# A change to a kernel

A Trainium2 kernel in raw Bass. Each change is traced through the code before it is run; then its result is given, and at the end why.

## The inputs

From the reference program:

~~~python
D_MODEL = 1024
BATCH = 1
SEQ = 512
DEPTH = 1
CHUNK = 64
N_FOX_HEADS = 8
N_SB_HEADS = 8
HEAD_DIM = D_MODEL // (N_FOX_HEADS + N_SB_HEADS)
FOX_WIDTH = N_FOX_HEADS * HEAD_DIM
SB_WIDTH = N_SB_HEADS * HEAD_DIM
MIX_WIDTH = FOX_WIDTH + SB_WIDTH
PROJ_DIM = 3 * FOX_WIDTH + N_FOX_HEADS + 3 * SB_WIDTH
Q_BLOCK = 128
N_EXPERTS = 32
TOP_K = 4
D_FF = D_MODEL
SWIGLU_LIMIT = 7.0
SWIGLU_ALPHA = 1.702
MOE_BLOCK = 128
RMS_EPS = 1e-5
kernel_name = "hymba_fox_stickbreaking_moe_block"
_drawn_inputs = setup_inputs
def setup_inputs(seed: int = 0) -> dict:
    key = jax.random.key(seed)
    ks = jax.random.split(key, 16)
    nrm = jax.random.normal
    L = DEPTH
    x = nrm(ks[0], (BATCH, SEQ, D_MODEL), jnp.float32)
    norm1_g = 1.0 + 0.02 * nrm(ks[1], (L, D_MODEL), jnp.float32)
    w_in = nrm(ks[2], (L, D_MODEL, PROJ_DIM), jnp.float32) * D_MODEL ** -0.5
    b_f = jnp.linspace(1.0, 5.0, N_FOX_HEADS, dtype=jnp.float32)[None, :] + 0.1 * nrm(ks[3], (L, N_FOX_HEADS), jnp.float32)
    g_fox = 1.0 + 0.02 * nrm(ks[4], (L, FOX_WIDTH), jnp.float32)
    g_sb = 1.0 + 0.02 * nrm(ks[5], (L, SB_WIDTH), jnp.float32)
    w_out = nrm(ks[6], (L, MIX_WIDTH, D_MODEL), jnp.float32) * MIX_WIDTH ** -0.5
    norm2_g = 1.0 + 0.02 * nrm(ks[7], (L, D_MODEL), jnp.float32)
    w_router = nrm(ks[8], (L, D_MODEL, N_EXPERTS), jnp.float32) * D_MODEL ** -0.5
    b_router = 0.01 * nrm(ks[9], (L, N_EXPERTS), jnp.float32)
    w1 = nrm(ks[10], (L, N_EXPERTS, D_MODEL, 2 * D_FF), jnp.float32) * D_MODEL ** -0.5
    b1 = 0.01 * nrm(ks[11], (L, N_EXPERTS, 2 * D_FF), jnp.float32)
    w2 = nrm(ks[12], (L, N_EXPERTS, D_FF, D_MODEL), jnp.float32) * D_FF ** -0.5
    b2 = 0.01 * nrm(ks[13], (L, N_EXPERTS, D_MODEL), jnp.float32)
    norm_f_g = 1.0 + 0.02 * nrm(ks[14], (D_MODEL,), jnp.float32)
    return {"x": x, "norm1_g": norm1_g, "w_in": w_in, "b_f": b_f, "g_fox": g_fox,
            "g_sb": g_sb, "w_out": w_out, "norm2_g": norm2_g, "w_router": w_router,
            "b_router": b_router, "w1": w1, "b1": b1, "w2": w2, "b2": b2,
            "norm_f_g": norm_f_g}
def setup_inputs(seed=0):
    import zlib
    import numpy as np
    out = dict(_drawn_inputs(seed))
    spreads = {}
    factors = {'b1': 8.0, 'b2': 8.0, 'norm_f_g': 2.876}
    for name, (base, spread) in spreads.items():
        noise = np.random.default_rng([zlib.crc32(name.encode()), seed]).standard_normal(out[name].shape)
        drawn = base * np.exp(spread * noise) if base else spread * noise
        out[name] = __import__('jax').numpy.asarray(drawn.astype(out[name].dtype))
    for name, factor in factors.items():
        out[name] = (out[name] * factor).astype(out[name].dtype)
    return out
~~~

## The kernel

This version passes the check below. Parts that the changes do not touch are left out, as marked.

~~~python
import concourse.bass as bass
from concourse import mybir
from contextlib import ExitStack
F32 = mybir.dt.float32
F32R = mybir.dt.float32r
BF16 = mybir.dt.bfloat16
I32 = mybir.dt.int32
U32 = mybir.dt.uint32
ACT = mybir.ActivationFunctionType
ALU = mybir.AluOpType
AX = mybir.AxisListType
P = 128
D = 1024
KT = D // P
S = 512
# ... lines 16 to 19 left out
E = 32
TOPK = 4
EPS = 1e-5
LIMIT = 7.0
ALPHA = 1.702
MASKED = -1e30
BANK = 512
# ... lines 27 to 29 left out
STAGES = 4
# ... lines 31 to 33 left out
OVER = S * TOPK // P - 1
ITEMS = E + OVER
TILES = 24
GROUPS = ((0, 1), (2,), (3,))
W_IN_LOADS, W_OUT_LOADS = 12, 4
W_IN_PIECES, W_OUT_PIECES = TILES, KT
MOE0 = W_IN_PIECES + W_OUT_PIECES
OPROJ_PIECES = W_OUT_PIECES
W1P, W2P = 2 * KT, KT
AWAY = float(S)
WIDE = OVER + 1
FIN = (0, 2, 6, 4)
# ... lines 46 to 77 left out
def build(nc, x, norm1_g, w_in, b_f, g_fox, g_sb, w_out, norm2_g, w_router, b_router, w1, b1, w2, b2,
# ... lines 79 to 83 left out
    with ExitStack() as ctx:
        def sb(name, shape, dt=F32):
            return ctx.enter_context(nc.sbuf_tensor(name, shape, dt))
        def sem(name):
            return ctx.enter_context(nc.semaphore(name))
# ... lines 89 to 96 left out
        act_at = nc.sbuf_base - 8 * KT * S
        qk = sb("qk", [P, 16, S])
# ... lines 99 to 108 left out
        before = sb("before", [P, P], BF16)
# ... lines 110 to 114 left out
        wtab = sb("wtab", [P, ITEMS])
# ... lines 116 to 122 left out
        def over(name, shape, dt, at):
            return nc.alloc_sbuf_tensor_at(name, shape, dt, offset=at)[:]
        def in_slot(name, shape, dt, z, first=0):
            return over(name, shape, dt, ring_at + 4 * (z * SLOT + first))
# ... lines 127 to 130 left out
        xT_hi = act_hi[:, 0:D].rearrange("p (k s) -> p k s", k=KT)
        xT_lo = act_lo[:, 0:D].rearrange("p (k s) -> p k s", k=KT)
# ... lines 133 to 139 left out
        sel_raw = in_slot("sel_raw", [P, NH, P], F32, 0)
        pt_hi = in_slot("pt_hi", [P, 2, 13, P], F32R, 0)
        pt_lo = in_slot("pt_lo", [P, 2, 13, P], F32R, 0, 26 * P)
        f_sum = in_slot("f_sum", [P, S], F32, 3, 1024)
        f_neg = in_slot("f_neg", [P, S], F32, 3, 1536)
        av_hi = in_slot("av_hi", [P, 2, 2, BANK], F32R, 4)
        av_lo = in_slot("av_lo", [P, 2, 2, BANK], F32R, 5)
        wf_hi = in_slot("wf_hi", [P, KT, P], F32R, 6)
        g1b = in_slot("g1b", [P, D], F32, 4, 1024)
        wf_lo = in_slot("wf_lo", [P, KT, P], F32R, 6, 1024)
        sqjunk = in_slot("sqjunk", [P, D], F32, 5, 1024)
        fox_hi = in_slot("fox_hi", [P, 4, S], F32R, 4)
        fox_lo = in_slot("fox_lo", [P, 4, S], F32R, 5)
        stick_hi = in_slot("stick_hi", [P, 4, S], F32R, 6)
        stick_lo = in_slot("stick_lo", [P, 4, S], F32R, 7)
        xs_all = in_slot("xs_all", [P, TT, D], F32, 6)
        xs = [xs_all[:, t, :] for t in range(TT)]
        q_hi = over("q_hi", [P, 2, S], F32R, qk_at)
        q_lo = over("q_lo", [P, 2, S], F32R, qk_at + 4096)
        k_hi = over("k_hi", [P, 2, S], F32R, qk_at + 8192)
        k_lo = over("k_lo", [P, 2, S], F32R, qk_at + 12288)
        v_hi = over("v_hi", [P, 2, TT, P], F32R, qk_at + 16384)
        v_lo = over("v_lo", [P, 2, TT, P], F32R, qk_at + 20480)
        vT = over("vT", [P, S], F32, qk_at + 24576)
        c_all = over("c_all", [P, S], F32R, qk_at + 26624)
        sel8 = over("sel8", [P, NH, P], F32R, qk_at + 28672)
        pbuf = over("pbuf", [P, 2, 2, BANK], F32, room_at)
        tri_raw = over("tri_raw", [P, P], F32, room_at)
        one_raw = over("one_raw", [P, P], F32, room_at + 512)
        f_max = over("f_max", [P, S], F32, room_at + 8192)
        bias1 = over("bias1", [P, D], F32R, room_at)
        wdT = over("wdT", [P, S], F32R, room_at + 4096)
        sel1 = over("sel1", [P, P], F32R, room_at + 6144)
        onehot = over("onehot", [P, S], F32R, room_at + 7168)
        sq_sum = [f_sum, f_neg]
        sq_new = f_max
        qk2 = qk[:].rearrange("p (a b) t -> p a (b t)", b=2)
        x2 = [ring[:, 10 * SLOT + t * D:10 * SLOT + (t + 1) * D] for t in range(TT)]
        tn = [qk2[:, i, :] for i in (0, 1, 4, 5)]
        tT = [slot(6 + h).rearrange("p (k t) -> p k t", k=4) for h in range(2)]
# ... lines 180 to 187 stand in the diff
        over_le = qk[:, 5, 0:OVER * E].rearrange("p (i e) -> p i e", e=E)
        over_hit = qk[:, 7, 0:16 * WIDE].rearrange("p (a n) -> p a n", n=WIDE)
        b1raw = slot(9)[:, 0:D]
        b2raw = over("b2raw", [P, D], F32, act_at + 4 * (KT * S + 3 * D))
        b2r = act_hi[:, 3 * D:4 * D]
        dense_all = over("dense_all", [P, D], F32, act_at + 4 * 3 * D)
        dense_k = dense_all[:, 0:512].rearrange("p (a e) -> p a e", e=E)
        dense = dense_all[:, 512:512 + 3 * TT * E].rearrange("p (t r e) -> p t r e", r=3, e=E)
        y_hi = act_hi[:, 2 * D:3 * D]
        y_lo = act_lo[:, 2 * D:3 * D]
        g2b = slot(8)[:, 0:D]
        small = slot(8)[:, D:2 * D]
# ... lines 200 to 205 left out
        rt = qk[:, 12:16, :].rearrange("p a t -> p (a t)")
# ... lines 207 to 209 left out
        oh = part(0, 512).rearrange("p (a e) -> p a e", e=E)
# ... lines 211 to 224 left out
        w_lo = part(916, 16)
        pick = part(952, 256).rearrange("p (a e) -> p a e", e=E)
        none = part(1976, 16)
        eidx = part(1992, OVER)
        zpair = [ctx.enter_context(nc.psum_tensor(f"zpair{i}", [P, 2, BANK], F32)) for i in range(2)]
        bank = [zpair[i // 2][:, i % 2, :] for i in range(4)]
        bank += [ctx.enter_context(nc.psum_tensor(f"bank{i}", [P, BANK], F32))[:] for i in range(4, 8)]
# ... lines 232 to 242 left out
        row1 = cols[:, 76:92]
# ... lines 244 to 271 left out
        r2_ready = sem("r2_ready")
        x2_out, tn_out = sem("x2_out"), sem("tn_out")
        x2_turned, tT_copied, logits_done, x2_gained = (sem(n) for n in ("x2_turned", "tT_copied", "logits_done", "x2_gained"))
# ... lines 275 to 280 stand in the diff
        b2_in, b2_hi, b2_lo = sem("b2_in"), sem("b2_hi"), sem("b2_lo")
        dense_r, dense_mm, wdT_hi, wdT_lo = sem("dense_ready"), sem("dense_mm"), sem("wdT_hi"), sem("wdT_lo")
        last_hi, last_col, last_lo_out, onehot_r = sem("last_hi"), sem("last_col"), sem("last_lo_out"), sem("onehot_ready")
        fin_mm, fin_added = sem("fin_mm"), sem("fin_added")
        gath_zero = sem("gath_zero")
        idx_copied, gathered, x_turned, xT_hi_r, xT_lo_r = (sem(n) for n in ("idx_copied", "gathered", "x_turned", "xT_hi_ready", "xT_lo_ready"))
# ... lines 287 to 297 left out
        def link(eng, name, ins):
            count[name] += 1
            ins.then_inc(steps[name], 1)
# ... lines 301 to 309 left out
        def piece_stage(stage, wo, g):
            if g < TILES:
                return stage[:, g % STAGES, :].rearrange("p (k n) -> p k n", k=KT)
            return stage[:, g % STAGES, :] if g < TILES + 4 else wo[:, g - TILES - 4, :]
# ... lines 314 to 317 left out
        class Run:
            def __init__(self, first, n, base):
                self.first, self.n, self.base = first, n, base
# ... lines 321 to 336 left out
        def _(sp):
# ... lines 338 to 366 left out
            for g in range(4):
                sp.dma_start(b1raw[32 * g:32 * g + 32, :], b1[0][:, g // 2 * D:(g // 2 + 1) * D]).then_inc(bias_in, 16)
# ... lines 369 to 398 left out
                load_w1(0, c, moe_slot(c))
            for c in range(SLOTS):
                if c == 0:
# ... lines 402 to 407 stand in the diff
                load_body(1, 0, c, None if c < 4 else MAIN.freed_first(c - 4))
            with sp.Fori(2, E) as t:
                for c in range(SLOTS):
# ... lines 411 to 419 left out
            n_over = sp.value_load(novi[0:1, 0:1], min_val=0, max_val=OVER)
            with sp.If(n_over > 0):
# ... lines 422 to 432 left out
                with sp.Fori(2, OVER) as t:
# ... lines 434 to 436 left out
                el = expert(OVER - 1)
                for c in range(KT, SLOTS):
                    z = moe_slot((24 * OVER - 8) // 2 + c - KT)
                    k = 2 * (c - KT)
                    sp.wait_ge(*REST.freed(OVER - 1, c - KT))
                    sp.dma_start(slot(z).rearrange("p (k n) -> p k n", k=2),
                                 w2_d[bass.ds(el, 1), k:k + 2].rearrange("e k p n -> p (e k) n")).then_inc(full[z], 16)
            sp.wait_ge(split_lo, MAIN.split(E - 1, W1P + W2P - 1))
# ... lines 445 to 453 left out
        def _(pool):
# ... lines 455 to 464 left out
            def constant(ins):
                made[0] += 1
                ins.then_inc(consts, 1)
# ... lines 468 to 490 left out
            constant(count_up(row1, [[P, TT], [0, TOPK]], -S, 1))
# ... lines 492 to 502 left out
            def gather(i):
                first = isinstance(i, int) and i == 0
                if first:
# ... lines 506 to 512 left out
                nc.gpsimd.indirect_dma_start(out=gath, out_offset=None, in_=tn_d[:, :],
                                             in_offset=bass.IndirectOffsetOnAxis(ap=gtab[:, 0:1] if first else gidx[:, 0:1], axis=0),
                                             bounds_check=bound, oob_is_err=False).then_inc(gathered, 16)
            def scatter(i):
# ... lines 517 to 521 left out
                nc.gpsimd.indirect_dma_start(out=x2_d[:, :], out_offset=bass.IndirectOffsetOnAxis(ap=sidx[:, 0:1], axis=0),
                                             in_=yout, in_offset=None, bounds_check=bound, oob_is_err=False,
                                             compute_op=ALU.add).then_inc(scattered, 16)
                pool.wait_ge(scattered, i * 16 + 16)
                pool.sem_inc(yout_free, 1)
# ... lines 527 to 555 stand in the diff
                link(pool, "pool", ins)
            def summed(x):
                for n in (16, 8, 4, 2, 1):
                    step(nc.gpsimd.tensor_tensor(x[:, :, 0:n], x[:, :, 0:n], x[:, :, n:2 * n], ALU.add))
            step(nc.gpsimd.tensor_tensor(over_oba, oh, oba.unsqueeze(1).to_broadcast([P, 16, E]), ALU.mult))
            summed(over_oba)
            step(nc.gpsimd.tensor_tensor(oba_k, over_oba[:, :, 0], jm, ALU.add))
            pool.sem_inc(over_item, 1)
            pool.wait_ge(over_cmp, 1)
            for c, values in enumerate((row1, w_hi.bitcast(F32), w_lo)):
                nc.gpsimd.tensor_tensor(over_pay[:, :, c, :], over_hit, values.unsqueeze(2).to_broadcast([P, 16, WIDE]), ALU.mult)
            summed(over_le)
            nc.gpsimd.tensor_copy(eidx, over_le[:, :, 0]).then_inc(over_made, 1)
            dk = dense_k.rearrange("p (t k) e -> p t k e", k=TOPK)
            step(nc.gpsimd.tensor_tensor(dense_k, oh, w4.unsqueeze(2).to_broadcast([P, 16, E]), ALU.mult))
            step(nc.gpsimd.tensor_tensor(dk[:, :, 0:2, :], dk[:, :, 0:2, :], dk[:, :, 2:4, :], ALU.add))
            for r in range(3):
                nc.gpsimd.tensor_tensor(dense[:, :, r, :], dk[:, :, 0, :], dk[:, :, 1, :], ALU.add).then_inc(dense_r, 1)
# ... lines 574 to 581 left out
            n_over = pool.value_load(novi[0:1, 0:1], min_val=0, max_val=OVER)
            def last_scatter():
# ... lines 584 to 587 left out
                for part, done, at in ((y_hi.bitcast(F32), scattered, 16 * E), (y_lo.bitcast(F32), last_lo_out, 16)):
                    nc.gpsimd.indirect_dma_start(out=x2_d[:, :], out_offset=bass.IndirectOffsetOnAxis(ap=sidx[:, 0:1], axis=0),
                                                 in_=part, in_offset=None, bounds_check=bound, oob_is_err=False,
                                                 compute_op=ALU.add).then_inc(done, 16)
# ... lines 592 to 604 left out
        def _(act):
            def hi(dst, src, wait_full, wait_used):
# ... lines 607 to 610 left out
                nc.scalar.copy(dst, src).then_inc(split_hi, 1)
# ... lines 612 to 617 left out
            def h_scale(t):
# ... lines 619 to 621 left out
                nc.scalar.activation(rs1[:, t:t + 1], ss1[:, t:t + 1], ACT.Ln, scale=1.0 / D, bias=epsc).then_inc(h_sq, 1)
# ... lines 623 to 640 left out
            def proj_evac(tile):
# ... lines 642 to 644 left out
                if r == 2:
                    if p:
                        act.wait_ge(v_turned, p)
                    nc.scalar.copy(vT[:], b).then_inc(vt_copied, 1)
# ... lines 649 to 653 left out
            def v_evac(p):
# ... lines 655 to 658 left out
                nc.scalar.copy(v_hi[:, p % 2], b.rearrange("p (t d) -> p t d", t=TT)).then_inc(proj_hi, 1)
# ... lines 660 to 680 left out
            def fox_exp(s):
# ... lines 682 to 688 left out
                for m in range(2):
                    ins = nc.scalar.activation(pbuf[:, b, m, 0:n], zpair[b][:, m, 0:n], ACT.Exp,
                                               bias=negmax[:, 2 * b + m:2 * b + m + 1],
                                               accum_out=rsum[:, 2 * b + m:2 * b + m + 1])
                ins.then_inc(p_ready, 1)
# ... lines 694 to 728 left out
            nc.scalar.copy(wf_hi[:].rearrange("p k (g c) -> p k g c", g=4)[:, :, :, 0:NH],
                           wfraw[:].unsqueeze(2).to_broadcast([P, KT, 4, NH])).then_inc(f_split, 1)
# ... lines 731 to 766 left out
            nc.scalar.copy(bias1[:], b1raw).then_inc(bias_hi, 1)
            def turned(j):
                act.wait_ge(x2_turned, j + 1)
                nc.scalar.copy(tT[j % 2][:, :, j // 2 * P:(j // 2 + 1) * P], fbank[j].rearrange("p (k t) -> p k t", k=4)).then_inc(tT_copied, 1)
# ... lines 771 to 773 left out
            def root(t):
                act.wait_ge(x2_sq, t + 1)
                nc.scalar.activation(rs2[:, t:t + 1], ss2[:, t:t + 1], ACT.Ln, scale=1.0 / D, bias=epsc).then_inc(x2_rs, 1)
# ... lines 777 to 782 left out
            def weights_exp(g):
                w = w4[:, TOPK * GROUPS[g][0]:TOPK * (GROUPS[g][-1] + 1)]
# ... lines 785 to 801 left out
            turned(7)
            root(3)
            normal(3)
# ... lines 805 to 812 stand in the diff
                   (full[z], turns) if h == 0 else None, used_at)
            def x_evac(t):
                act.wait_ge(x_turned, t + 1)
                nc.scalar.copy(xT_hi[:, 0:4, :], bank[6][:].rearrange("p (k t) -> p k t", k=4)).then_inc(xT_hi_r, 1)
                nc.scalar.copy(xT_hi[:, 4:8, :], bank[7][:].rearrange("p (k t) -> p k t", k=4)).then_inc(xT_hi_r, 1)
            def a_evac(t):
                act.wait_ge(a_turned, t + 1)
                for h in range(2):
                    nc.scalar.copy(aT_hi[:, 4 * h:4 * h + 4, :], bank[6 + h][:].rearrange("p (k t) -> p k t", k=4)).then_inc(aT_hi_r, 1)
            def gate(t):
                act.wait_ge(clipped, 2 * t + 1)
                wait(act, act_made, t)
                nc.scalar.activation(sig, glu, ACT.Gelu_apprx_sigmoid).then_inc(sig_done, 1)
            def y_evac(t, used_at):
# ... lines 827 to 829 left out
                for h in range(2):
                    ins = nc.scalar.activation(yout[:, h * BANK:(h + 1) * BANK], bank[4 + h][:], ACT.Copy,
                                               scale=wcol[:])
                ins.then_inc(y_ready, 1)
            def run_items(run):
                q0, n, b, T0 = run.first, run.n, run.base, run.turn0
                ub = b - OPROJ_PIECES
                def turns(z, k):
                    return 16 * (loads_before(z) + k)
# ... lines 839 to 854 stand in the diff
                        s = j // 2
# ... lines 856 to 861 stand in the diff
                            a_evac(t - 1)
                        if j == 14 and first and b == MOE0:
                            act.wait_ge(dense_mm, 1)
                            nc.scalar.copy(wdT[0:96, :], bank[4][0:96, :]).then_inc(wdT_hi, 1)
                        if j == 19:
                            gate(t)
                        if j == 21 and not last:
                            x_evac(t + 1)
                body(1, first=True)
# ... lines 871 to 873 left out
                y_evac(q0 + n - 2, ub + 24 * n - 8)
                a_evac(q0 + n - 1)
                for j in range(W2P):
                    c = (24 * n - 8) // 2 + j // 2
                    z = moe_slot(c)
                    hi_moe(j, z, turns(z, T0 + c // SLOTS + 1), ub + 24 * n - 8 + j - STAGES + 1)
                if b != MOE0:
                    y_evac(q0 + n - 1, ub + 24 * n)
# ... lines 882 to 889 left out
            nc.scalar.copy(b2r[0:96, :], b2raw[0:96, :]).then_inc(b2_hi, 1)
            last_high(MAIN.base - OPROJ_PIECES + 24 * E)
            act.wait_ge(over_ready, 1)
            n_over = act.value_load(novi[0:1, 0:1], min_val=0, max_val=OVER)
# ... lines 894 to 896 left out
            for t in range(TT):
# ... lines 898 to 900 left out
                nc.scalar.activation(rs3[:, t:t + 1], ss3[:, t:t + 1], ACT.Sqrt, scale=1.0 / D, bias=epsc).then_inc(fin_rs, 1)
        @block.vector
        def _(dve):
            def chained(ins):
                link(dve, "dve", ins)
            def loose(ins):
                count["dve"] += 1
                ins.then_inc(steps["dve"], 1)
# ... lines 909 to 914 left out
            def h_scaled(t):
                dve.wait_ge(h_rs, t + 1)
                nc.vector.scalar_tensor_tensor(out=xs[t], in0=xs[t], scalar=r1[:, t:t + 1], in1=g1b,
                                               op0=ALU.mult, op1=ALU.mult).then_inc(h_norm, 1)
# ... lines 919 to 935 left out
            def proj_lo_part(tile):
# ... lines 937 to 948 left out
                nc.vector.scalar_tensor_tensor(out=l[:, p % 2, :], in0=b, scalar=1.0 if r else HD ** -0.5,
                                               in1=h[:, p % 2, :].bitcast(F32), op0=ALU.mult, op1=ALU.subtract).then_inc(proj_lo, 1)
            def forget_gate(part):
                if part == 0:
                    dve.wait_ge(f_mm, 1)
                    nc.vector.tensor_scalar(f_sum[:], bank[5], bfc, None, ALU.add).then_inc(f_steps, 1)
                    dve.wait_ge(f_steps, 1)
                    nc.vector.scalar_tensor_tensor(out=f_neg[:], in0=f_sum[:], scalar=-1.0, in1=f_sum[:], op0=ALU.mult, op1=ALU.min).then_inc(f_steps, 1)
# ... lines 957 to 960 left out
                else:
                    nc.vector.tensor_copy(c_all[:], f_sum[:]).then_inc(c_split, 1)
                    dve.wait_ge(c_split, 1)
                    for g in (1, 3):
                        r = slice(32 * g, 32 * g + 32)
                        ins = nc.vector.tensor_tensor(c_all[r, :], f_sum[r, :], c_all[r, :].bitcast(F32), ALU.subtract)
                    ins.then_inc(c_split, 1)
            def sp_cols(i):
                return slice(P * i * (i + 1) // 2, P * (i + 1) * (i + 2) // 2)
            def softplus(s):
# ... lines 971 to 973 left out
                nc.vector.scalar_tensor_tensor(out=l[:, :, 0:n], in0=zpair[s % 2][:, :, 0:n], scalar=0.0,
                                               in1=l[:, :, 0:n], op0=ALU.max, op1=ALU.add).then_inc(sp_raw, 1)
# ... lines 976 to 990 left out
            def fox_max(s):
# ... lines 992 to 996 left out
                nc.vector.tensor_scalar(negmax[:, 2 * b:2 * b + 2], smax, -1.0, None, ALU.mult).then_inc(neg_ready, 1)
            def fox_scale(s):
# ... lines 999 to 1001 left out
                for m in range(2):
                    ins = nc.vector.tensor_scalar(pbuf[:, b, m, 0:n], pbuf[:, b, m, 0:n],
                                                  rinv[:, 2 * b + m:2 * b + m + 1], None, ALU.mult)
                ins.then_inc(ps_ready, 1)
# ... lines 1006 to 1011 left out
            def mix_lo_part(kind, c):
                hi_t, lo_t = (stick_hi, stick_lo) if kind else (fox_hi, fox_lo)
                done = 2 * (4 * (1 - kind) + c)
                for m in range(2):
                    half = slice(64 * m, 64 * m + 64)
                    dve.wait_ge(mix_sq, done + m + 1)
                    nc.vector.scalar_tensor_tensor(out=lo_t[half, c, :], in0=obank[m][half, :],
                                                   scalar=gmix[half, 4 * kind + c:4 * kind + c + 1],
                                                   in1=hi_t[half, c, :].bitcast(F32), op0=ALU.mult, op1=ALU.subtract).then_inc(mix_lo, 1)
                if c:
                    if c > 1:
                        dve.wait_ge(sq_added, 3 * (1 - kind) + c - 1)
                    ins = nc.vector.tensor_tensor(sq_sum[kind][:], sq_sum[kind][:], sq_new[:], ALU.add).then_inc(sq_added, 1)
# ... lines 1025 to 1027 left out
            def add_oproj(half, j, b):
# ... lines 1029 to 1034 left out
                nc.vector.scalar_tensor_tensor(out=dst, in0=b, scalar=rm[:, o + t:o + t + 1], in1=dst,
                                               op0=ALU.mult, op1=ALU.add).then_inc(x2_add, 1)
# ... lines 1037 to 1095 left out
            nc.vector.tensor_tensor(wrg, wrt, g2col.unsqueeze(2).to_broadcast([P, KT, E]), ALU.mult).then_inc(wrg_ready, 1)
# ... lines 1097 to 1099 left out
            def lists(g):
# ... lines 1101 to 1116 left out
                nc.vector.tensor_tensor(w4[:, a].rearrange("p (t k) -> p t k", k=TOPK), v84[:, :, 0:TOPK],
                                        v84[:, :, 0:1].to_broadcast([P, n, TOPK]), ALU.subtract).then_inc(exp_in, 1)
                dve.wait_ge(steps["dve"], count["dve"])
                chained(nc.vector.tensor_copy(kf[:, a].rearrange("p (t k) -> p t k", k=TOPK), i84))
                chained(nc.vector.tensor_tensor(oh[:, a], iota_e.unsqueeze(1).to_broadcast([P, TOPK * n, E]),
                                                kf[:, a].unsqueeze(2).to_broadcast([P, TOPK * n, E]), ALU.is_equal))
                with nc.allow_low_precision(reason="the sum of at most one 1 and zeros is exact"):
                    nc.vector.tensor_reduce(chosen[:, ts[0] * E:(ts[0] + n) * E].rearrange("p (t e) -> p t e", e=E),
                                            oh[:, a].rearrange("p (t k) e -> p t e k", k=TOPK), AX.X, ALU.add).then_inc(onehots, 1)
            def softmax(g):
                ts = GROUPS[g]
                n = len(ts)
                a = slice(TOPK * ts[0], TOPK * (ts[0] + n))
                w, s = w4[:, a].rearrange("p (t k) -> p t k", k=TOPK), sumw[:, ts[0]:ts[0] + n]
                dve.wait_ge(exp_out, g + 1)
                chained(nc.vector.tensor_reduce(s, w, AX.X, ALU.add))
                chained(nc.vector.reciprocal(s, s))
                chained(nc.vector.tensor_tensor(w, w, s.unsqueeze(2).to_broadcast([P, n, TOPK]), ALU.mult))
                chained(nc.vector.tensor_copy(w_hi[:, a], w4[:, a]))
                nc.vector.tensor_tensor(w_lo[:, a], w4[:, a], w_hi[:, a].bitcast(F32), ALU.subtract).then_inc(w_ready, 1)
            def slots(g):
                ts = GROUPS[g]
                n = len(ts)
                a = slice(TOPK * ts[0], TOPK * (ts[0] + n))
                pos = pos_bank[g][:, 0:n * E].rearrange("p (t e) -> p t e", e=E)
                dve.wait_ge(pos_mm, g + 1)
                chained(nc.vector.tensor_tensor(pick[:, 0:TOPK * n].rearrange("p (t k) e -> p t k e", k=TOPK),
                                                oh[:, a].rearrange("p (t k) e -> p t k e", k=TOPK),
                                                pos.unsqueeze(2).to_broadcast([P, n, TOPK, E]), ALU.mult))
                chained(nc.vector.tensor_reduce(pos_k[:, a], pick[:, 0:TOPK * n], AX.X, ALU.add))
                nc.vector.tensor_tensor(ohslot[:, a], iotas[:].unsqueeze(1).to_broadcast([P, TOPK * n, P]),
                                        pos_k[:, a].unsqueeze(2).to_broadcast([P, TOPK * n, P]), ALU.is_equal).then_inc(slots_ready, 1)
# ... lines 1149 to 1152 left out
                nc.vector.tensor_tensor(bias1[r, :], b1raw[r, :], bias1[r, :].bitcast(F32), ALU.subtract).then_inc(bias_lo, 1)
            add_oproj(1, 6, fbank[6])
            lists(0)
            add_oproj(1, 7, fbank[7])
# ... lines 1157 to 1169 stand in the diff
                chained(nc.vector.tensor_scalar(nov, cnt, float(P), None, ALU.is_gt))
                for j in (2, 3):
                    chained(nc.vector.scalar_tensor_tensor(out=nov, in0=cnt, scalar=float(j * P), in1=nov, op0=ALU.is_gt, op1=ALU.add))
                chained(nc.vector.tensor_tensor_scan(incl, nov, ones[:, 0:E], 0.0, ALU.add, ALU.mult))
                chained(nc.vector.tensor_tensor(oba, incl, nov, ALU.subtract))
                chained(nc.vector.tensor_scalar(jk, pos_k, float(P), None, ALU.is_ge))
                for j in (2, 3):
                    chained(nc.vector.scalar_tensor_tensor(out=jk, in0=pos_k, scalar=float(j * P), in1=jk, op0=ALU.is_ge, op1=ALU.add))
# ... lines 1178 to 1185 stand in the diff
                                        slot_k.unsqueeze(2).to_broadcast([P, 16, P]), ALU.is_equal)
                nc.vector.tensor_tensor(over_le, incl.unsqueeze(1).to_broadcast([P, OVER, E]),
                                        iotas[:, 0:OVER].unsqueeze(2).to_broadcast([P, OVER, E]), ALU.is_le)
# ... lines 1189 to 1199 stand in the diff
            def lo_moe(j, z, at):
                h = j % 2
                lo(stage_lo[:, j % STAGES, :], slot(z)[:, h * PIECE:(h + 1) * PIECE], stage_hi[:, j % STAGES, :], at)
            def turned_lo(dst_lo, dst_hi, ready, done, t):
                for h in range(2):
                    n = 4
                    dve.wait_ge(ready, t * 2 + (h + 1))
                    nc.vector.tensor_tensor(dst_lo[:, 4 * h:4 * h + n, :], bank[6 + h][:, 0:n * P].rearrange("p (k t) -> p k t", k=n),
                                            dst_hi[:, 4 * h:4 * h + n, :].bitcast(F32), ALU.subtract).then_inc(done, 1)
            def at_col(tab, i, rows=P):
                return tab[0:rows, i:i + 1] if isinstance(i, int) else tab[0:rows, bass.ds(i, 1)]
            def select1(i):
                wait(dve, sel1_used, i)
                nc.vector.tensor_copy(sel1[:], at_col(seltab, i).to_broadcast([P, P])).then_inc(sel1_r, 1)
            def weights(i):
                wait(dve, y_ready, i)
                nc.vector.tensor_copy(wcol[:], at_col(wtab, i)).then_inc(weight_ready, 1)
            def clip(t, part_, used_at):
                if part_ == 0:
                    dve.wait_ge(used, used_at)
                    wait(dve, sig_done, t)
                    for h in range(2):
                        ins = nc.vector.tensor_scalar(glu[:, h * BANK:(h + 1) * BANK], bank[h][:], LIMIT, None, ALU.min)
                else:
                    wait(dve, a_turned, t)
                    for h in range(2):
                        ins = nc.vector.tensor_scalar(lin[:, h * BANK:(h + 1) * BANK], bank[2 + h][:], LIMIT, -LIMIT,
                                                      ALU.min, ALU.max)
                ins.then_inc(clipped, 1)
            def gated(t):
                dve.wait_ge(sig_done, t + 1)
                dve.wait_ge(clipped, t * 2 + 2)
                nc.vector.scalar_tensor_tensor(out=lin, in0=lin, scalar=1.0, in1=sig, op0=ALU.add, op1=ALU.mult).then_inc(act_made, 1)
            def run_items(run):
                q0, n, b = run.first, run.n, run.base
# ... lines 1235 to 1261 stand in the diff
                        if j == 7 and not last:
                            select1(t + 1)
                        if j == 12:
                            turned_lo(aT_lo, aT_hi, aT_hi_r, aT_lo_r, t - 1)
                        if j == 14 and first and b == MOE0:
                            dve.wait_ge(wdT_hi, 1)
                            nc.vector.tensor_tensor(wdT[32:64, :], bank[4][32:64, :], wdT[32:64, :].bitcast(F32), ALU.subtract).then_inc(wdT_lo, 1)
                        if j == 18:
                            clip(t, 0, r * 24 + (ub - 8 + W1P))
                            clip(t, 1, None)
                        if j == 21 and not last:
                            turned_lo(xT_lo, xT_hi, xT_hi_r, xT_lo_r, t + 1)
                body(1, first=True)
# ... lines 1275 to 1277 left out
                gated(q0 + n - 1)
                turned_lo(aT_lo, aT_hi, aT_hi_r, aT_lo_r, q0 + n - 1)
                for j in range(W2P):
                    c = (24 * n - 8) // 2 + j // 2
                    lo_moe(j, moe_slot(c), run.split(n, j))
                    if j == 0:
                        weights(q0 + n - 1)
            def last_low():
                for h in range(2):
                    half = slice(h * BANK, (h + 1) * BANK)
                    dve.wait_ge(last_hi, h + 1)
                    ins = nc.vector.scalar_tensor_tensor(out=y_lo[:, half], in0=bank[4 + h][:], scalar=wcol[:],
                                                         in1=y_hi[:, half].bitcast(F32), op0=ALU.mult, op1=ALU.subtract)
                ins.then_inc(y_ready, 1)
# ... lines 1292 to 1296 left out
            n_over = dve.value_load(novi[0:1, 0:1], min_val=0, max_val=OVER)
            with dve.If(n_over > 0):
                dve.wait_ge(last_col, 1)
                nc.vector.tensor_scalar(last_rows[:], last_rows[:], 2.0 * S, None, ALU.add).then_inc(last_col, 1)
# ... lines 1301 to 1303 left out
            for t in range(TT):
                nc.vector.tensor_scalar(onehot[:, t * P:(t + 1) * P], iotas[:], float(t * P), last_rows[:], ALU.add, ALU.is_equal).then_inc(onehot_r, 1)
            dve.wait_ge(gf_in, 16)
            def added(t):
                dve.wait_ge(fin_in[t], 16)
                dve.wait_ge(fin_mm, t + 1)
                for h in range(2):
                    half = total(t)[:, h * BANK:(h + 1) * BANK]
                    ins = nc.vector.tensor_tensor(half, bank[FIN[t] + h], half, ALU.add)
                ins.then_inc(fin_added, 1)
            def final(t):
# ... lines 1315 to 1317 left out
                nc.vector.scalar_tensor_tensor(out=acc, in0=acc, scalar=r3[:, t:t + 1], in1=gfb, op0=ALU.mult,
                                               op1=ALU.mult).then_inc(fin_ready, 1)
# ... lines 1320 to 1326 left out
        def _(pe):
# ... lines 1328 to 1509 left out
            pe.wait_ge(split_lo, MOE0 - 1)
# ... lines 1511 to 1519 left out
            pe.wait_ge(split_lo, MOE0)
# ... lines 1521 to 1541 left out
            def positions(g):
                pe.wait_ge(onehots, g + 1)
                ts = GROUPS[g]
                for t in ts:
                    for v in range(t + 1):
# ... lines 1547 to 1560 stand in the diff
            fox_block(5)
            turn_x2(2)
            turn_x2(3)
# ... lines 1564 to 1568 left out
            turn_x2(5)
            fox_block(7)
            positions(0)
            logits(2)
# ... lines 1573 to 1589 stand in the diff
                mm.then_inc(over_mm, 1)
            def turn_x(t):
                pe.wait_ge(gathered, t * 16 + 16)
                for k in range(KT):
# ... lines 1594 to 1606 left out
                mm.then_inc(sel1_used, 1)
            def second_free(t):
                wait(pe, y_ready, t)
                pe.wait_ge(wdT_lo, 1)
# ... lines 1611 to 1616 stand in the diff
            def multiply(j, at, T_hi, T_lo, k, b0, stop, start=False):
                pe.wait_ge(split_lo, at)
                for (w, m) in ((T_hi, stage_hi), (T_hi, stage_lo), (T_lo, stage_hi)):
                    for h in range(2):
                        mm = pe.matmul(bank[b0 + h][:], w[:, k, :], m[:, j % STAGES, h * BANK:(h + 1) * BANK],
                                       start=start and w is T_hi and m is stage_hi, stop=stop and w is T_lo)
                mm.then_inc(used, 1)
            def run_items(run):
# ... lines 1625 to 1632 stand in the diff
                    over_table()
# ... lines 1634 to 1641 stand in the diff
                        if j == 10 and first and b == MOE0:
                            dense_turn()
                    pe.wait_ge(aT_lo_r, t * 2)
                    if not last:
                        turn_x(t + 1)
                    second_free(t - 1)
                    for j in range(W2P):
                        multiply(j, run.split(r, W1P + j), aT_hi, aT_lo, j, 4, j == KT - 1, j == 0)
                body(1, first=True)
# ... lines 1651 to 1653 left out
                turn_a(q0 + n - 1)
                pe.wait_ge(aT_lo_r, 2 * (q0 + n))
                second_free(q0 + n - 1)
                for j in range(W2P):
# ... lines 1658 to 1661 left out
            n_over = pe.value_load(novi[0:1, 0:1], min_val=0, max_val=OVER)
            with pe.If(n_over > 0):
                run_items(REST)
                pe.wait_ge(y_ready, ITEMS)
# ... lines 1666 to 1699 left out
~~~

## The check

Each version is built for the chip and then run in the instruction-level simulator with its race detector on. The run must end, and the outputs must be finite and agree with the reference within bounds. A version can fail by a data race, a semaphore race, a deadlock, NaN or inf, wrong values, a read of memory that it has not written, or a refusal by the build. The simulator fills memory that was never written with NaN and refuses most reads of bytes that still belong to an earlier tile.

## Change 1, to the kernel above

~~~diff
--- before.py
+++ after.py
@@ -180,8 +180,8 @@
         ohslot = over("ohslot", [P, 16, P], F32R, qk_at + 16 * S)
         over_slot = over("over_slot", [P, 16, P], F32R, qk_at + 32 * S)
         pay_at = qk_at + 48 * S + 4 * 1208
-        pays = [over("pay01", [P, 8, 3, E], F32R, pay_at), in_slot("pay2", [P, 4, 3, E], F32R, 8, 1632),
-                over("pay3", [P, 4, 3, E], F32R, pay_at)]
+        pays = [over("pay01", [P, 8, 3, E], F32R, pay_at), in_slot("pay2", [P, 4, 3, E], F32R, 9, D),
+                in_slot("pay3", [P, 4, 3, E], F32R, 9, D + 12 * E)]
         over_pay = over("over_pay", [P, 16, 3, WIDE], F32R, pay_at)
         w_hi = over("w_hi", [P, 16], F32R, qk_at + 48 * S + 4 * 936)
         over_oba = qk[:, 4, :].rearrange("p (a e) -> p a e", e=E)
@@ -275,6 +275,7 @@
         wrg_ready, lg_mm = sem("wrg_ready"), sem("lg_mm")
         exp_in, exp_out, onehots, pos_mm, counted = (sem(n) for n in ("exp_in", "exp_out", "onehots", "pos_mm", "counted"))
         w_ready, pay_ready, slots_ready, tab_mm, tables, wt_copied = (sem(n) for n in ("w_ready", "pay_ready", "slots_ready", "tab_mm", "tables", "wt_copied"))
+        rows_ready, wt_mm, wt_added = sem("rows_ready"), sem("wt_mm"), sem("wt_added")
         over_in, over_item, over_cmp, over_made, over_mm, over_copied, over_ready = (
             sem(n) for n in ("over_in", "over_item", "over_cmp", "over_made", "over_mm", "over_copied", "over_ready"))
         bias_hi, bias_lo = sem("bias_hi"), sem("bias_lo")
@@ -402,6 +403,7 @@
                     sp.wait_ge(tables, 1)
                 if c == 1:
                     sp.wait_ge(bias_lo, 2)
+                    sp.wait_ge(wt_mm, 1)
                 if c == 2:
                     sp.wait_ge(x2_out, 16 * TT)
                     sp.wait_ge(x2_turned, 2 * TT)
@@ -527,29 +529,32 @@
             def gained(t):
                 pool.wait_ge(x2_add, 2 * TT + 2 * t + 2)
                 nc.gpsimd.tensor_tensor(tn[t], x2[t], g2b, ALU.mult).then_inc(x2_gained, 1)
-            def payload(g):
+            def paid(g, c, values):
                 a, n = TOPK * GROUPS[g][0], TOPK * len(GROUPS[g])
+                return nc.gpsimd.tensor_tensor(pays[g][:, :, c, :], oh[:, a:a + n], values[:, a:a + n].unsqueeze(2).to_broadcast([P, n, E]), ALU.mult)
+            def pay_rows(g):
                 pool.wait_ge(onehots, g + 1)
+                paid(g, 0, row1).then_inc(rows_ready, 1)
+            def pay_weights(g):
                 pool.wait_ge(w_ready, g + 1)
-                if g == 2:
-                    pool.wait_ge(tab_mm, 1)
-                for c, values in enumerate((row1, w_hi.bitcast(F32), w_lo)):
-                    ins = nc.gpsimd.tensor_tensor(pays[g][:, :, c, :], oh[:, a:a + n], values[:, a:a + n].unsqueeze(2).to_broadcast([P, n, E]), ALU.mult)
-                ins.then_inc(pay_ready, 1)
+                paid(g, 1, w_hi.bitcast(F32))
+                paid(g, 2, w_lo).then_inc(pay_ready, 1)
             pool.wait_ge(g2_in, 16)
             gained(0)
             gained(1)
             gained(2)
-            payload(0)
+            pay_rows(0)
             gained(3)
-            payload(1)
-            payload(2)
+            pay_rows(1)
+            pay_rows(2)
             pool.wait_ge(tn_out, 16 * TT)
             nc.gpsimd.memset(gath, 0.0).then_inc(gath_zero, 1)
             pool.sem_inc(yout_free, 1)
             pool.wait_ge(gath_zero, 1)
             pool.wait_ge(tables, 1)
             gather(0)
+            for g in range(len(GROUPS)):
+                pay_weights(g)
             gather(1)
             pool.wait_ge(over_in, 1)
             def step(ins):
@@ -805,8 +810,6 @@
             weights_exp(1)
             weights_exp(2)
             nc.scalar.preload_act_table_set("gelu_apprx_sigmoid_and_others")
-            act.wait_ge(tables, 1)
-            nc.scalar.copy(wtab[:, 0:E], bank[5][:, E:2 * E]).then_inc(wt_copied, 1)
             def hi_moe(j, z, turns, used_at):
                 h = j % 2
                 hi(stage_hi[:, j % STAGES, :], slot(z)[:, h * PIECE:(h + 1) * PIECE],
@@ -839,16 +842,14 @@
                 for j in range(W1P):
                     if j == STAGES:
                         x_evac(q0)
+                        if b == MOE0:
+                            act.wait_ge(wt_mm, 1)
+                            nc.scalar.copy(wtab[:, 0:E], bank[4][:, 0:E]).then_inc(wt_copied, 1)
                     z = moe_slot(j // 2)
                     if b == MOE0 and j < STAGES:
                         hi_moe(j, z, turns(z, T0 + 1), None)
                     else:
                         hi_moe(j, z, turns(z, T0 + 1), ub + j - STAGES + 1)
-                gate(q0)
-                x_evac(q0 + 1)
-                if b == MOE0:
-                    act.wait_ge(over_copied, 1)
-                    nc.scalar.copy(wtab[:, E:ITEMS], bank[5][:, P + WIDE:P + WIDE + OVER]).then_inc(over_copied, 1)
                 def body(r, first=False, last=False):
                     t = r + q0
                     for j in range(W1P + W2P):
@@ -856,6 +857,12 @@
                         z = (s + 8) % SLOTS
                         k = T0 if s < 4 else T0 + 1
                         hi_moe(j, z, r * 16 + turns(z, k), r * 24 + (ub - 8 + j - STAGES + 1))
+                        if j == 2 and first:
+                            x_evac(q0 + 1)
+                            gate(q0)
+                        if j == 5 and first and b == MOE0:
+                            act.wait_ge(over_copied, 1)
+                            nc.scalar.copy(wtab[:, E:ITEMS], bank[5][:, P + WIDE:P + WIDE + OVER]).then_inc(over_copied, 1)
                         if j == 3 and not first:
                             y_evac(t - 2, r * 24 + (ub - 8))
                         if j == 12:
@@ -1157,13 +1164,13 @@
             softmax(0)
             lists(1)
             slots(0)
-            softmax(1)
             lists(2)
             slots(1)
-            softmax(2)
             slots(2)
+            softmax(1)
             dve.wait_ge(tab_mm, 3)
             nc.vector.tensor_scalar(gtab[:, 0:E], bank[5][:, 0:E], AWAY, None, ALU.add).then_inc(tables, 1)
+            softmax(2)
             def overflow():
                 cnt = bank[1][:, 2 * E:3 * E]
                 dve.wait_ge(counted, 1)
@@ -1178,8 +1185,9 @@
                 chained(nc.vector.scalar_tensor_tensor(out=slot_k, in0=jk, scalar=-float(P), in1=pos_k, op0=ALU.mult, op1=ALU.add))
                 chained(nc.vector.tensor_scalar(none, jk, 0.0, -float(S), ALU.is_equal, ALU.mult))
                 nc.vector.scalar_tensor_tensor(out=jm, in0=jk, scalar=-1.0, in1=none, op0=ALU.add, op1=ALU.add).then_inc(over_in, 1)
+            def weight_table():
                 dve.wait_ge(wt_copied, 1)
-                chained(nc.vector.tensor_tensor(wtab[:, 0:E], wtab[:, 0:E], bank[5][:, 2 * E:3 * E], ALU.add))
+                nc.vector.tensor_tensor(wtab[:, 0:E], wtab[:, 0:E], bank[4][:, E:2 * E], ALU.add).then_inc(wt_added, 1)
             def over_lists():
                 dve.wait_ge(over_item, 1)
                 nc.vector.tensor_tensor(over_slot, iotas[:].unsqueeze(1).to_broadcast([P, 16, P]),
@@ -1189,11 +1197,13 @@
                 nc.vector.tensor_tensor(over_hit, iotas[:, 0:WIDE].unsqueeze(1).to_broadcast([P, 16, WIDE]),
                                         oba_k.unsqueeze(2).to_broadcast([P, 16, WIDE]), ALU.is_equal).then_inc(over_cmp, 1)
             def over_tables():
+                dve.wait_ge(over_made, 1)
                 chained(nc.vector.tensor_scalar(seltab[:, E:ITEMS], eidx, pmod, None, ALU.is_equal))
                 chained(nc.vector.tensor_scalar(eidtab[0:1, 0:OVER], eidx[0:1, :], E - 1.0, None, ALU.min))
                 chained(nc.vector.tensor_copy(novi[:], incl[0:1, E - 1:E]))
                 dve.wait_ge(over_mm, 1)
                 nc.vector.tensor_scalar(gtab[:, E:ITEMS], bank[5][:, P:P + OVER], AWAY, None, ALU.add).then_inc(over_copied, 1)
+            def over_weights():
                 dve.wait_ge(over_copied, 2)
                 nc.vector.tensor_tensor(wtab[:, E:ITEMS], wtab[:, E:ITEMS], bank[5][:, P + 2 * WIDE:P + 2 * WIDE + OVER], ALU.add).then_inc(over_ready, 1)
             overflow()
@@ -1235,27 +1245,33 @@
                 ub = b - OPROJ_PIECES
                 select1(q0)
                 for j in range(W1P):
-                    if j == STAGES:
+                    if j == STAGES - 1:
                         turned_lo(xT_lo, xT_hi, xT_hi_r, xT_lo_r, q0)
                     lo_moe(j, moe_slot(j // 2), run.split0 + j + 1)
-                    if j == 2:
+                    if j == 6:
+                        if b == MOE0:
+                            weight_table()
+                            dve.wait_ge(wt_added, 1)
                         weights(q0)
                     if j == 4:
                         select1(q0 + 1)
                     if j == 8 and b == MOE0:
                         over_lists()
-                if b == MOE0:
-                    dve.wait_ge(over_made, 1)
-                clip(q0, 0, ub + W1P)
-                clip(q0, 1, ub + W1P)
-                turned_lo(xT_lo, xT_hi, xT_hi_r, xT_lo_r, q0 + 1)
-                if b == MOE0:
-                    over_tables()
                 def body(r, first=False, last=False):
                     t = r + q0
                     for j in range(W1P + W2P):
                         lo_moe(j, (j // 2 + 8) % SLOTS, run.split(r, j))
-                        if j == 1:
+                        if j == 2 and first:
+                            clip(q0, 0, ub + W1P)
+                            clip(q0, 1, ub + W1P)
+                            turned_lo(xT_lo, xT_hi, xT_hi_r, xT_lo_r, q0 + 1)
+                        if j == 3 and first:
+                            if b == MOE0:
+                                over_tables()
+                            gated(q0)
+                        if j == 6 and first and b == MOE0:
+                            over_weights()
+                        if j == 1 and not first:
                             gated(t - 1)
                         if j == 5 and not first:
                             weights(t - 1)
@@ -1547,14 +1563,22 @@
                         mm = pe.matmul(pos_bank[g][:, (t - ts[0]) * E:(t - ts[0] + 1) * E], (before if v == t else onesB)[:],
                                        chosen[:, v * E:(v + 1) * E], start=v == 0, stop=v == t)
                 mm.then_inc(pos_mm, 1)
-            def table(g):
+            def row_table(g):
                 pe.wait_ge(slots_ready, g + 1)
-                pe.wait_ge(pay_ready, g + 1)
+                pe.wait_ge(rows_ready, g + 1)
                 a0 = TOPK * GROUPS[g][0]
                 for a in range(a0, TOPK * (GROUPS[g][-1] + 1)):
-                    mm = pe.matmul(bank[5][:, 0:3 * E], ohslot[:, a, :], pays[g][:, a - a0].rearrange("p c e -> p (c e)"),
+                    mm = pe.matmul(bank[5][:, 0:E], ohslot[:, a, :], pays[g][:, a - a0, 0, :],
                                    start=a == 0, stop=a == 4 * TOPK - 1)
                 mm.then_inc(tab_mm, 1)
+            def weight_table():
+                for g, tiles in enumerate(GROUPS):
+                    pe.wait_ge(pay_ready, g + 1)
+                    a0 = TOPK * tiles[0]
+                    for a in range(a0, TOPK * (tiles[-1] + 1)):
+                        mm = pe.matmul(bank[4][:, 0:2 * E], ohslot[:, a, :], pays[g][:, a - a0, 1:3, :].rearrange("p c e -> p (c e)"),
+                                       start=a == 0, stop=a == 4 * TOPK - 1)
+                mm.then_inc(wt_mm, 1)
             fox_block(4)
             turn_x2(0)
             turn_x2(1)
@@ -1573,17 +1597,17 @@
             turn_x2(6)
             turn_x2(7)
             logits(3)
-            table(0)
             positions(1)
-            table(1)
+            row_table(0)
             positions(2)
+            row_table(1)
             for v in range(TT):
                 mm = pe.matmul(bank[1][:, 2 * E:3 * E], onesB[:], chosen[:, v * E:(v + 1) * E], start=v == 0, stop=v == TT - 1)
             mm.then_inc(counted, 1)
-            table(2)
+            row_table(2)
             def over_table():
                 pe.wait_ge(over_made, 1)
-                pe.wait_ge(wt_copied, 1)
+                pe.wait_ge(tables, 1)
                 for a in range(4 * TOPK):
                     mm = pe.matmul(bank[5][:, P:P + 3 * WIDE], over_slot[:, a, :], over_pay[:, a].rearrange("p c n -> p (c n)"),
                                    start=a == 0, stop=a == 4 * TOPK - 1)
@@ -1611,6 +1635,7 @@
                 pe.wait_ge(over_ready, 1)
             def dense_turn():
                 pe.wait_ge(dense_r, 3)
+                pe.wait_ge(wt_added, 1)
                 for t in range(TT):
                     mm = pe.transpose(bank[4][0:96, t * P:(t + 1) * P], dense[:, t].rearrange("p r e -> p (r e)"), identF[:])
                 mm.then_inc(dense_mm, 1)
@@ -1625,8 +1650,12 @@
                 q0, n, b, T0 = run.first, run.n, run.base, run.turn0
                 bias_1(q0)
                 turn_x(q0)
-                pe.wait_ge(xT_lo_r, 2 * q0 + 2)
+                if b == MOE0:
+                    weight_table()
+                pe.wait_ge(xT_lo_r, 2 * q0 + 1)
                 for j in range(W1P):
+                    if j == W2P:
+                        pe.wait_ge(xT_lo_r, 2 * q0 + 2)
                     multiply(j, run.split0 + j + 1, xT_hi, xT_lo, j // 2, 2 * (j % 2), j >= W1P - 2)
                 turn_x(q0 + 1)
                 if b == MOE0:
@@ -1634,8 +1663,10 @@
                 def body(r, first=False, last=False):
                     t = r + q0
                     bias_1(t)
-                    pe.wait_ge(xT_lo_r, t * 2 + 2)
+                    pe.wait_ge(xT_lo_r, t * 2 + (1 if first else 2))
                     for j in range(W1P):
+                        if j == W2P and first:
+                            pe.wait_ge(xT_lo_r, t * 2 + 2)
                         multiply(j, run.split(r, j), xT_hi, xT_lo, j // 2, 2 * (j % 2), j >= W1P - 2)
                         if j == 8:
                             turn_a(t - 1)
~~~

### Trace

1. Inventory, in diff order.
 - `pays[1]` and `pays[2]` move to slot 9, from element D and D+12*E.
 - New semaphores: `rows_ready`, `wt_mm`, `wt_added`.
 - SP waits `wt_mm` before load c == 1.
 - Pool's `payload` splits into `pay_rows` and `pay_weights`; the latter runs after `gather(0)`. The `tab_mm` wait is gone.
 - ACT copies `wtab[:, 0:E]` from bank 4 at j == STAGES. `x_evac(q0+1)` and `gate(q0)` move into body j == 2, the overflow weight copy to j == 5.
 - DVE reorders the softmaxes, splits out `weight_table` and `over_weights`, and moves clip, `turned_lo` and `gated` into body(1).
 - PE's `table` splits into `row_table` (bank 5, 0:E) and `weight_table` (bank 4, 0:2E), the latter after `turn_x(q0)`. `over_table` waits `tables`; `dense_turn` waits `wt_added`; `xT_lo_r` waits are halved.

2. Do the new payloads fit? Each is 4·3·32 = 384 elements. Slot 9 holds `b1raw` in 0:D; `pay2` takes D to D+384 and `pay3` D+384 to D+768, since 12·E = 384. These are disjoint. Load c == 1, by the `(s + 8) % SLOTS` numbering in the body, refills slot 9, and it now waits `wt_mm` as well as `bias_lo`. Since `wt_mm` follows the last of the 16 matmuls, that refill is closed.

3. Does the SP wait close a cycle? ACT's hi pieces j = 2, 3 need load 1, which needs `wt_mm`. PE reaches `weight_table` after `bias_1(q0)` and `turn_x(q0)` and waits for `pay_ready` 3. Pool gives that after `gather(0)`, which needs `tables` and `w_ready` 3. DVE issues `softmax(2)` right after `tables`, with no dependence on the expert loop. No cycle.

4. First item's halves. DVE runs `turned_lo` at j == 3, before lo piece 3; ACT runs `x_evac(q0)` at j == 4 after hi pieces 0 to 3, which have no `used` wait. PE needs `xT_lo_r` 1 for j = 0..7, where k = j//2 is 0..3, the first half, and waits for 2 at j == 8, where k = 4. `turned_lo` increments once per half in that order. Correct.

5. Body(1) on ACT and DVE. With r = 1, hi piece 2 needs `used` ≥ ub+15 and piece 3 needs ub+16, both met by the first item's 16 pieces. ACT then runs `x_evac(q0+1)` and `gate(q0)`; DVE's clips after lo piece 2 need `used` = ub+16 and supply `clipped`. Piece 4 needs ub+17, so PE must have passed `over_table`, which needs `over_made` from Pool; Pool needs `over_cmp` from first-loop j == 8. DVE at j == 3 waits `over_mm`, from the last matmul of the same `over_table`. The waits run forward.

6. Banks. `weight_table` writes bank 4 after `turn_x(q0)`, hence after `gathered`, `tables` and the DVE work before it. ACT reads 0:E, then `wt_copied` lets DVE read E:2E, then `wt_added` releases `dense_turn`. In bank 5, `over_table` waits `tables`, the last read of 0:E. The overflow columns pass DVE, ACT, DVE through `over_copied` 1 and 2, and `second_free` ends with `pe.wait_ge(over_ready, 1)`. The Trainium skill's PSUM page says two engines on one bank and quadrant at once is an error; these waits separate them.

7. `over_pay` and `pay01` share `pay_at` (768 elements each). Can Pool overwrite `pay01` while `weight_table` reads it? Pool writes `over_pay` after `over_cmp`, which DVE gives at j == 8. DVE has by then, at j == 6, waited `wt_copied`, which follows ACT's wait on `wt_mm`. Closed.

8. `weight_table` is also a new, late reader of `ohslot`. Who overwrites it? `qk` is `[P, 16, S]` in F32, so a row is 2048 = 4·S bytes. `ohslot` sits at `qk_at + 16 * S`, length 16·128·4 = 8192 bytes: rows 4 to 7. The base is confirmed by `rt = qk[:, 12:16, :]` against `w_hi` at `qk_at + 48 * S`. Now `over_oba = qk[:, 4, :]` is row 4, exactly `ohslot[:, 0:4, :]`; `over_le` is in row 5 and `over_hit` in row 7.

9. `over_le` and `over_hit` are written by DVE in `over_lists` at j == 8, after the j == 6 wait on `wt_copied`. Those two close as in step 7.

10. `over_oba` is written by Pool: `step(nc.gpsimd.tensor_tensor(over_oba, oh, oba..., ALU.mult))`. In front stand `pay_weights` for g = 0..2, `gather(1)`, and `pool.wait_ge(over_in, 1)`. DVE increments `over_in` at the end of `overflow()`, before its expert loop. The PE work it implies is `tab_mm` ≥ 3 and `counted`. Before the change, `tab_mm` 3 meant every `ohslot` read was over; now it covers only `row_table`.

11. Could another wait order it? `summed` and `over_item` come after the write. `pay_ready` runs from Pool to PE, the wrong direction. Of `gather(1)` some lines are left out; before it, its buffer `gath` is read by PE only in `turn_x(0)`, which precedes `weight_table` on PE, so freeing that buffer says nothing about `weight_table`. Those unchanged lines cannot name `wt_mm` or `wt_added`, which are new, and a gather wait on later PE output is not printed. The printed waiters on `wt_mm` are SP and ACT.

12. Timing on this path: PE sits in `turn_x(q0)` until `gathered` 16, then reads `ohslot[:, 0]` to `ohslot[:, 15]` under `pay_ready`. Pool, after its third payload, has only `gather(1)` and an `over_in` that depends on DVE alone before writing row 4. The write and the reads of a = 0..3 are unordered. If the write lands first, slot one-hots become `oh * oba` values and the weight table is wrong; either way the accesses race.

13. Weighing: halves, banks, slot 9, `over_pay` and the waits close. Pool's write of `over_oba` against PE's postponed `ohslot` reads has no printed semaphore between them, and a race detector meets that before any output comparison. The forecast is a data race, with wrong values as the weaker second.

Verdict before the run: it fails with a data race (chance of passing: 7 in 100).

### Result

The version failed with a data race.

~~~text
RaceCondition: Single-core race (core 0)
WRITE(qk) without proper synchronization with prior op READ(ohslot_85) which is PE instruction #1691, but this WRITE is only synchronized with PE instructions through #1690.
Prior Instruction I-5839 :  PE Matmult wait:S[pay_ready]>=1 out=[dt.float32@bank4_set:[[512, 128], [1, 64]]] in=[dt.float32r@pay01_87_set+32:[[768, 128], [1, 64]], dt.float32r@ohslot_85_set:[[2048, 128], [1, 128]]] start_tensor_calc=True stop_tensor_calc=False tile_size=(128, 128) tile_position=(0, 0) 
Current Instruction I-783 :  PL TensorTensor wait:S[over_in]>=1 out=[dt.float32@qk_set+2048:[[8192, 128], [1, 512]]] in=[dt.float32@qk_set+6144:[[8192, 128], [1, 512]], dt.float32@qk_set+7028:[[8192, 128], [0, 16], [1, 32]]] op=AluOpType.mult  update:S[pool_steps]++1
Prior Instruction Traceback:
  File
~~~

## Trying a fix

Steps 8, 10 and 12 found this fault: Pool's I-783, released by `over_in`, writes row 4 (`qk_set+2048`) over `ohslot`, which I-5839, PE #1691 and first matmul of `weight_table`, reads. Pool needs `wt_mm`, raised by the last matmul, before `over_oba`. The traceback is cut.

~~~diff
--- before.py
+++ after.py
@@ -558,4 +558,5 @@
             gather(1)
             pool.wait_ge(over_in, 1)
+            pool.wait_ge(wt_mm, 1)
             def step(ins):
                 link(pool, "pool", ins)
~~~

`wt_mm` counts the last of 16 in-order matmuls, so row 4 is free when Pool writes. No printed cycle appears: those matmuls need `gather(0)` and three `pay_ready` increments, all earlier on Pool, and DVE passes `wt_copied` at j == 6 before it needs `over_item` at j == 8. The remaining risk is a later fault, in the moved clips or overflow tables, that the run never reached, and left-out waits in `gather(1)`. Chance of passing: 85 in 100.

The patched version failed with a data race.

~~~text
RaceCondition: Single-core race (core 0)
WRITE(qk) without proper synchronization with prior op READ(qk) which is Pool instruction #71, but this WRITE is only synchronized with Pool instructions through #67.
Prior Instruction I-803 :  PL TensorTensor out=[dt.float32@qk_set+2560:[[8192, 128], [32, 15], [1, 16]]] in=[dt.float32@qk_set+2560:[[8192, 128], [32, 15], [1, 16]], dt.float32@qk_set+2576:[[8192, 128], [32, 15], [1, 16]]] op=AluOpType.add  update:S[pool_steps]++1
Current Instruction I-3178 : DVE TensorScalarPtr out=[dt.float32@qk_set+2560:[[8192, 128], [1, 512]]] in=[dt.float32@zpair1_set+512:[[1024, 128], [1, 512]], 7, -7] op0=AluOpType.min reverse0=False op1=AluOpType.max reverse1=False apply_transpose=False is_tensor_scalar_addr=False is_scalar_tensor_tensor=False is_tensor_tensor_scan=False negate_second_output=False  update:S[clipped]++1
~~~

### A second try, on top of the first

The first fault is gone: the race on `ohslot` no longer shows, and one behind it does. Prior I-803, Pool #71, is the last pass (n = 1) of `summed(over_le)`, on `qk_set+2560`: 5·512, row 5. Current I-3178 is DVE's `clip(q0, 1, ub + W1P)`: limits 7 and -7, second half of `lin`, the same 512 elements. DVE is synchronized with Pool only through #67. Before the change, `dve.wait_ge(over_made, 1)` stood ahead of both clips. The change put that wait into `over_tables` at j == 3, after the clips at j == 2. Pool raises `over_made` on the copy into `eidx` after `summed(over_le)`. The wait belongs before `clip(q0, 0, ub + W1P)`, which restores the old order for both clips and, through `clipped`, for `gate`; the one in `over_tables` becomes redundant.

~~~diff
--- before.py
+++ after.py
@@ -1264,4 +1264,6 @@
                         lo_moe(j, (j // 2 + 8) % SLOTS, run.split(r, j))
                         if j == 2 and first:
+                            if b == MOE0:
+                                dve.wait_ge(over_made, 1)
                             clip(q0, 0, ub + W1P)
                             clip(q0, 1, ub + W1P)
~~~

With `over_made` counted before either clip, Pool's reads of row 5 and of `over_hit` in row 7 are over. No new cycle appears: Pool needs `wt_mm`, `over_item` and `over_cmp`, supplied before body(1), and the original code also made the clips wait for Pool. `b == MOE0` keeps the second run unchanged. The remaining risk is a third hidden fault in the moved `over_tables`, `over_weights` or the later items, which neither run reached. Chance of passing: 80 in 100.

The patched version passed the check.

The run confirms the patched version as a whole; it was not run on a chip. The two patches together cure both faults; the second makes both first-item clips wait for Pool's sums, as they did before the change. A wait between the clips would cover the reported pair.

"last pass (n = 1)": offset 2576 makes it n = 16. "the same 512 elements": `over_le` has 480. "Pool needs" `over_item`: Pool raises it.

## Why change 1 failed

The deciding rule is the message's: a write must be ordered after prior reads of the same bytes. In the passing kernel the weight columns were in the same matmuls as `tab_mm`, so the wait on `over_in` protected `ohslot` too.

The second fault has the same rule. A wait guards everything that comes after it on its engine: moving it past a write takes the guard away from that write, unless another wait or an explicit drain gives the same order, even where the values the wait stands for are read later.

The Trainium skill's big-picture page says engines run independently and calls unsynchronised access to one memory a real hazard. A chip could therefore read altered one-hots; which lands first there is not run.

The trace in hindsight. The forecast was right, with the reported cause. Steps 8 and 10 decided it.

Step 1 is false in saying that `gated` moves into body(1): it stood there at j == 1 and moves to j == 3. The step also leaves out that `dve.wait_ge(over_made, 1)` moves into `over_tables`, behind the clips.

Step 12 is false in "an `over_in` that depends on DVE alone": DVE's own waits, `tab_mm` 3 and `counted`, come from PE, as step 10 had stated.

Steps 10 and 11 leaned on left-out lines of `gather`; the first result settles that doubt. The ring and slot numbering in step 2 is inferred from the body, because `moe_slot` is not printed. Recounted and holding: 384 and 768 elements, and `used` at ub+15, ub+16 and ub+17.

A second fault was missed. Step 5 followed the moved clips for deadlock, not for the scratch they overwrite, and step 9 closed `over_le` against `ohslot` readers without asking who writes row 5 next. So step 13's list, in which "the waits close", was too wide. The patched version orders both places.

To carry over. When matmuls are split and one half is postponed, list every buffer that the late half reads, including scratch aliased under other names. Check that each later writer is ordered after the late half's reads, and not only after the early half's. When a wait moves later, check every access that it used to precede and now follows.
